# A change to a kernel

A Trainium2 kernel in Tile for eight cores. Each change is traced through the code before it is run; then its result is given, and at the end why.

## The inputs

From the reference program:

~~~python
D_MODEL = 1024
BATCH = 1
SEQ = 1024
DEPTH = 4
CTX_LEN = 256
GRID_W = 64
N_MIXERS = 3
WIDTH = D_MODEL
POOL_WINDOWS = (2, 4, 8, 16)
N_POOL_GROUPS = 4
POOL_GROUP = WIDTH // N_POOL_GROUPS
HEAD_DIM = 64
N_HEADS = WIDTH // HEAD_DIM
WIN_ROWS_MAX = 8
WIN_COLS = 16
CONV_WIDTH = 3
EPS = 1e-6
N_POOL_LAYERS = (DEPTH + 2) // 3
N_NA_LAYERS = (DEPTH + 1) // 3
N_CONV_LAYERS = DEPTH // 3
kernel_name = "hybrid_pool_natten_shortconv_dit"
_drawn_inputs = setup_float32
def setup_float32(seed: int = 0) -> dict:
    key = jax.random.key(0)
    ks = jax.random.split(key, 20)
    nrm = jax.random.normal
    d, w = D_MODEL, WIDTH
    return {
        "x": nrm(ks[0], (BATCH, SEQ, d), jnp.float32),
        "c": nrm(ks[1], (BATCH, d), jnp.float32),
        "ctx": nrm(ks[2], (BATCH, CTX_LEN, d), jnp.float32),
        "c_ctx": nrm(ks[3], (d,), jnp.float32),
        "norm_g": 1.0 + 0.02 * nrm(ks[4], (DEPTH, d), jnp.float32),
        "ada_w": 0.5 * d ** -0.5 * nrm(ks[5], (DEPTH, d, 3 * d), jnp.float32),
        "ada_b": 0.01 * nrm(ks[6], (DEPTH, 3 * d), jnp.float32),
        "pool_w_in": d ** -0.5 * nrm(ks[7], (N_POOL_LAYERS, d, 2 * w), jnp.float32),
        "pool_w_grp": POOL_GROUP ** -0.5 * nrm(ks[8], (N_POOL_LAYERS, N_POOL_GROUPS, POOL_GROUP, POOL_GROUP), jnp.float32),
        "pool_scale": 1.0 + 0.1 * nrm(ks[9], (N_POOL_LAYERS, w), jnp.float32),
        "pool_w_out": w ** -0.5 * nrm(ks[10], (N_POOL_LAYERS, w, d), jnp.float32),
        "na_w_in": d ** -0.5 * nrm(ks[11], (N_NA_LAYERS, d, 4 * w), jnp.float32),
        "na_rpb": 0.1 * nrm(ks[12], (N_NA_LAYERS, N_HEADS, 2 * WIN_ROWS_MAX - 1, 2 * WIN_COLS - 1), jnp.float32),
        "na_w_out": w ** -0.5 * nrm(ks[13], (N_NA_LAYERS, w, d), jnp.float32),
        "conv_w_in": d ** -0.5 * nrm(ks[14], (N_CONV_LAYERS, d, 4 * w), jnp.float32),
        "conv_dw": CONV_WIDTH ** -0.5 * nrm(ks[15], (N_CONV_LAYERS, CONV_WIDTH, w), jnp.float32),
        "conv_db": 0.01 * nrm(ks[16], (N_CONV_LAYERS, w), jnp.float32),
        "conv_w_out": w ** -0.5 * nrm(ks[17], (N_CONV_LAYERS, w, d), jnp.float32),
        "final_g": 1.0 + 0.02 * nrm(ks[18], (d,), jnp.float32),
    }
def setup_float32(seed=0):
    import zlib
    import numpy as np
    out = dict(_drawn_inputs(seed))
    spreads = {}
    factors = {'ctx': 2.981,
     'norm_g': 4.291,
     'ada_b': 3.778,
     'na_rpb': 8.0,
     'conv_db': 64.0,
     'final_g': 8.147}
    for name, (base, spread) in spreads.items():
        noise = np.random.default_rng([zlib.crc32(name.encode()), seed]).standard_normal(out[name].shape)
        drawn = base * np.exp(spread * noise) if base else spread * noise
        out[name] = __import__('jax').numpy.asarray(drawn.astype(out[name].dtype))
    for name, factor in factors.items():
        out[name] = (out[name] * factor).astype(out[name].dtype)
    return out
def setup_inputs():
    return {k: jnp.asarray(v).astype(jnp.bfloat16) for k, v in setup_float32(0).items()}
~~~

## The kernel

This version passes the check below. Parts that the changes do not touch are left out, as marked.

~~~python
import numpy as np
import ml_dtypes
import concourse.bass as bass
from concourse import mybir
from concourse.kernels.custom_comms.operand import get_peer_info
from concourse.libnrt import PhysicalAddress
BF = mybir.dt.bfloat16
H = mybir.dt.float16
F32 = mybir.dt.float32
ALU = mybir.AluOpType
ACTF = mybir.ActivationFunctionType
AX = mybir.AxisListType
GROUP = [list(range(8))]
EPS = 1e-6
WINDOWS = (2, 4, 8, 16)
NEG = -30000.0
def input_shard_spec():
    eight = ("core_a", "core_b", "hbm")
    return {
        "ada_w": (None, None, eight),
        "ada_b": (None, eight),
        "na_rpb": (None, eight, None, None),
    }
# ... lines 24 to 43 left out
def _mask_tables():
    col = np.full((128, 4, 32), NEG, np.float32)
    row = np.full((128, 12), NEG, np.float32)
    starts = (0, 8, 24, 32)
    for p in range(128):
        ri, c = (p % 64) // 16, p % 16
        for cb in range(4):
            q = cb * 16 + c
            lo = min(max(q - 8, 0), 48) - starts[cb]
            col[p, cb, lo:lo + 16] = 0.0
        row[p, ri:ri + 8] = 0.0
    return col, row
def _side_start(r):
    return 32 * r - 8 * ((r + 7) // 8) - 8 * (r // 7)
def _perm():
    m = np.zeros((128, 128), np.float32)
    for p in range(128):
        h, ri, c = p // 64, (p % 64) // 16, p % 16
        m[h * 64 + (3 - ri) * 16 + (15 - c), p] = 1.0
    return m
def _bf(a):
    return np.ascontiguousarray(a).astype(ml_dtypes.bfloat16)
def _h(a):
    return np.ascontiguousarray(a).astype(np.float16)
def _logical_cores(node):
    found = [PhysicalAddress.from_phys(i, node_id=node) for i in range(128)]
    return {pa.to_logical(): pa for pa in found}
def kernel(tc, ins, outs):
    nc = tc.nc
    out = outs[0][0]
    on_node = [_logical_cores(node) for node in range(4)]
    pe, dve, act, pool = nc.tensor, nc.vector, nc.scalar, nc.gpsimd
    mx, lx, rx = _pool_tables(1024, 128)
    mc, lc, rc = _pool_tables(256, 32)
    cmask, rmask = _mask_tables()
# ... lines 79 to 81 left out
    halo = np.zeros((8, 128, 4, 2, 8), np.float32)
    halo[:, 0:8, :, 1, :] = rx
    halo[:, 32:40, :, 0, :] = lx
    tab[:, :, 640:704] = halo.reshape(8, 128, 64)
# ... lines 86 to 103 left out
    with (
        tc.tile_pool(name="const", bufs=1) as cp,
        tc.tile_pool(name="wts", bufs=1) as wp,
        tc.tile_pool(name="acts", bufs=1) as ap_,
        tc.tile_pool(name="small", bufs=2) as sp,
        tc.tile_pool(name="dscr", bufs=1, space=bass.MemoryType.DRAM) as dp,
        tc.psum_pool(name="ps", bufs=2) as pp,
        tc.manual_schedule(engines={mybir.EngineType.PE, mybir.EngineType.Activation, mybir.EngineType.SP, mybir.EngineType.DVE, mybir.EngineType.Pool}),
    ):
        xin, cin = ins["x"][0], ins["ctx"][0]
        recent = []
        def wdma(dst, src, after=None):
            d = nc.sync.dma_start(out=dst, in_=src)
            sync = mybir.DependencyInfo(mybir.DependencyClass.Sync, mybir.DependencyReason.DATA)
            if len(recent) >= 5:
                tc.add_manual_dep(d.ins, recent[-5], sync, reason="bounded queue")
            if after is not None:
                tc.add_manual_dep(d.ins, after, sync, reason="behind the exchange")
            recent.append(d.ins.name)
        def load_ada(l, between=None, after=None):
            t = wp.tile([128, 8, 384], BF, name="ada", bufs=2)
            v = ins["ada_w"][l].rearrange("(k p) n -> p k n", p=128)
            for k in range(0, 8, 4):
                wdma(t[:, k:k + 4, :], v[:, k:k + 4, :], after)
                after = None
                if between is not None and k == 0:
                    between()
            return t
        ones = cp.tile([128, 128], H, name="ones")
        dve.memset(ones[:], 1.0)
        wz = ap_.tile([128, 512], BF, name="wz", tag="gs")
        dve.memset(wz[:], 0.0)
        hc0 = ap_.tile([128, 1024], BF, name="hc0", tag="hc")
        dve.memset(hc0[:], 0.0)
        ident = cp.tile([128, 128], H, name="ident")
        c_in = sp.tile([16, 128], BF, name="c_in", tag="p", bufs=6)
        ctan = sp.tile([128, 16], F32, name="ctan")
        nc.scalar.dma_start(out=c_in[0:8, :], in_=ins["c"][0].rearrange("(k q) -> k q", q=128))
        act.activation(ctan[:, 0:1], ones[:, 0:1], ACTF.Tanh)
        nc.scalar.dma_start(out=c_in[8:16, :], in_=ins["c_ctx"].rearrange("(k q) -> k q", q=128))
        nc.scalar.dma_start(out=ident[:], in_=ident_d[:, :])
        prm_a = sp.tile([44, 128], BF, name="prm_a", tag="p", bufs=6)
        nc.gpsimd.dma_start(out=prm_a[0:32, :], in_=ins["norm_g"].rearrange("l (k q) -> (l k) q", q=128))
        nc.gpsimd.dma_start(out=prm_a[32:44, :], in_=ins["ada_b"].rearrange("l (t q) -> (l t) q", q=128))
        p_pid = nc.gpsimd.partition_id()
        tabt = cp.tile([128, 864], H, name="tabt")
        nc.gpsimd.dma_start(out=tabt[:], in_=tab_d[bass.ds(p_pid * 128, 128), :])
        at_ = {}
        def own_index():
            p = nc.sync.partition_id()
            at_.update(own=p, next=(p + 1) % 8, prev=(p + 7) % 8, side=p * 32 - ((p + 7) // 8 + p // 7) * 8)
        ada0 = load_ada(0, own_index)
        sp_pid, s_next, s_prev = at_["own"], at_["next"], at_["prev"]
        xb = ap_.tile([128, 1024], BF, name="xb")
        nc.sync.dma_start(out=xb[:], in_=xin[bass.ds(sp_pid * 128, 128), :])
        nc.sync.dma_start(out=hc0[64:112, :], in_=cin[bass.ds(nc.s_assert_within(at_["side"], 0, 208, skip_runtime_bounds_check_because="the core index is below 8"), 48), :])
        nc.sync.dma_start(out=hc0[0:8, :], in_=xin[bass.ds(s_next * 128, 8), :])
        nc.sync.dma_start(out=hc0[32:40, :], in_=xin[bass.ds(s_prev * 128 + 120, 8), :])
        mhalf = cp.tile([128, 1], F32, name="mhalf")
        pool.memset(mhalf[:], -0.5)
        ceps = cp.tile([128, 1], F32, name="ceps")
        pool.memset(ceps[:], 1024 * EPS)
        def load_half(src, src0, after=None, free=0):
            t = wp.tile([128, 8, 1024], BF, name="w16", bufs=4)
            v = src.rearrange("(k p) n -> p k n", p=128)
            for s in range(0, 1024, 512):
                for k in range(0, 8, 2):
                    wdma(t[:, k:k + 2, s:s + 512], v[:, k:k + 2, src0 + s:src0 + s + 512], after if free == 0 else None)
                    free -= 1
            return t
        def load_wout(src, after=None):
            t = wp.tile([128, 8, 1024], BF, name="wout", bufs=2)
            v = src.rearrange("(k p) n -> p k n", p=128)
            for k in range(8):
                wdma(t[:, k:k + 1, :], v[:, k:k + 1, :], after)
                after = None
            return t
        def load_grp(j):
            t = wp.tile([128, 4, 2, 256], BF, name="wgrp", bufs=1)
            for g in range(0, 4, 2):
                wdma(t[:, g:g + 2].rearrange("p g k n -> p (g k) n"), ins["pool_w_grp"][j, g:g + 2].rearrange("g (k p) n -> p (g k) n", p=128))
            return t
        w0u = load_half(ins["pool_w_in"][0], 0)
        w0g = load_half(ins["pool_w_in"][0], 1024)
        prm_b = sp.tile([48, 128], BF, name="prm_b", tag="p", bufs=6)
        cb_ = ap_.tile([32, 1024], BF, name="cb_")
        rdram = dp.tile([2, 512], BF, name="rdram")
        mflat = ap_.tile([128, 392], BF, name="mflat", tag="recvk")
        restt = ap_.tile([128, 268], H, name="restt", tag="tG")
# ... lines 193 to 205 left out
        g0 = load_grp(0)
        ada1 = load_ada(1)
        wo0 = load_wout(ins["pool_w_out"][0])
        def warm(n, src, tag="s2"):
            ps = pp.tile([128, 512], F32, name="warm", tag=tag)
            for _ in range(n):
                pe.matmul(ps[:, 0:src.shape[1]], ones[:], src[:], start=True, stop=True)
        def condition():
            warm(6, wz)
            c_ps = pp.tile([128, 512], F32, name="mm")
            pe.matmul(c_ps[:, 0:16], c_in[:], ident[0:16, 0:16], start=True, stop=True)
            cpr = sp.tile([128, 16], F32, name="cpr")
            dve.tensor_copy(cpr[:], c_ps[:, 0:16])
            act.activation(ctan[:], cpr[:], ACTF.Tanh, scale=0.5)
            csl = sp.tile([128, 16], F32, name="csl")
            dve.scalar_tensor_tensor(csl[:], ctan[:], 1.0, cpr[:], op0=ALU.add, op1=ALU.mult)
            dve.tensor_scalar(cst[:].rearrange("p k w -> p w k"), csl[:].rearrange("p (w k) -> p w k", w=2), 0.5, None, op0=ALU.mult)
            warm(2, wz)
        cst = cp.tile([128, 8, 2], H, name="cst")
        prm = cp.tile([128, 92], F32, name="prm")
        hprm = cp.tile([128, 48], F32, name="hprm")
        def params(src, p0, p1):
            ps = pp.tile([128, 512], F32, name="pt")
            pe.matmul(ps[:, 0:p1 - p0], src[:], ident[0:p1 - p0, 0:p1 - p0], start=True, stop=True)
            dve.tensor_copy(prm[:, p0:p1], ps[:, 0:p1 - p0])
        def mod_part(l, wt, send, i, before_add=None, tag="pt"):
            ps = pp.tile([128, 512], F32, name="mp", tag=tag)
            for t in range(3):
                for k in range(8):
                    pe.matmul(ps[:, 2 * t:2 * t + 2], wt[:, k, t * 128:(t + 1) * 128], cst[:, k, :], start=k == 0, stop=k == 7)
            if before_add is not None:
                before_add()
            dve.tensor_tensor(
                send[:, i * 6:(i + 1) * 6].rearrange("p (t w) -> p t w", w=2),
                ps[:, 0:6].rearrange("p (t w) -> p t w", w=2),
                prm[:, 32 + 3 * l:35 + 3 * l].unsqueeze(2).broadcast_to([128, 3, 2]),
                op=ALU.add,
            )
        def mod_share(layers, send):
            m = len(layers) * 6
            allm = sp.tile([128, 8, 18], F32, name="mall", tag=f"mall{layers[0]}", bufs=1)
# ... lines 247 to 249 left out
            def take():
                out_ = {}
                for i, l in enumerate(layers):
                    md = cp.tile([128, 24, 2], F32, name=f"md{l}")
                    dve.tensor_copy(md[:].rearrange("p (R t) w -> p R (t w)", t=3), allm[:, :, i * 6:(i + 1) * 6])
                    out_[l] = {}
                    for w in range(2 if l < 2 else 1):
                        a = cp.tile([128, 8], F32, name=f"a{l}{w}")
                        dve.scalar_tensor_tensor(a[:], md[:, 8:16, w], 1.0, prm[:, 8 * l:8 * l + 8], op0=ALU.add, op1=ALU.mult)
                        out_[l][w] = (a, md[:, 0:8, w], md[:, 16:24, w])
                return out_
            return take
        def gate_eye(gcol):
            dg = sp.tile([128, 8, 128], H, name="dg", bufs=1)
            pool.tensor_tensor(dg[:], ident[:].unsqueeze(1).broadcast_to([128, 8, 128]), gcol.unsqueeze(2).broadcast_to([128, 8, 128]), op=ALU.mult)
            return dg
        def gate_row(l, w, gcol, dg=None):
            rows = 128 if w == 0 else 32
            dg = dg or gate_eye(gcol)
            gt = ap_.tile([rows, 1024], H, name=f"gate{l}{w}", tag=f"gate{l if w == 0 else 2}", bufs=1)
            gp = pp.tile([128, 1024], F32, name="s2")
            for hh in range(2):
                pe.matmul(gp[0:rows, hh * 512:(hh + 1) * 512], ones[:, 0:rows], dg[:, hh * 4:(hh + 1) * 4, :].rearrange("p a b -> p (a b)"), start=True, stop=True)
            act.copy(gt[:], gp[0:rows, :])
            return gt
        SEGS = ((0, 512), (512, 768), (768, 1024))
        def rms(src, rows, name, segs=((0, 1024),), aside=None):
            junk = sp.tile([128, 1024], BF, name="junk", bufs=1)
            ss = sp.tile([rows, 3], F32, name="ss" + name)
            r = sp.tile([rows, 1], F32, name="rs" + name)
            for i, (c0, c1) in enumerate(segs):
                act.activation(junk[0:rows, c0:c1], src[:, c0:c1], ACTF.Square, accum_out=ss[:, i:i + 1])
                if aside is not None:
                    aside(c0, c1)
            if len(segs) == 1:
                dve.tensor_scalar(ss[:, 0:1], ss[:, 0:1], 1024 * EPS, None, op0=ALU.add)
            else:
                dve.scalar_tensor_tensor(ss[:, 1:2], ss[:, 0:1], 1024 * EPS, ss[:, 1:2], op0=ALU.add, op1=ALU.add)
                dve.tensor_tensor(ss[:, 0:1], ss[:, 1:2], ss[:, 2:3], op=ALU.add)
            pool.tensor_tensor(r[:], ss[:, 0:1], mhalf[0:rows, :], op=ALU.pow)
            return r
        def act_table(func):
            act.activation(sp.tile([128, 1], F32, name="dummy")[:], ones[:, 0:1], func)
        def root(parts, name, mean=False):
            junk = sp.tile([128, 1024], BF, name="junk", bufs=1)
            ss = sp.tile([128, 4], F32, name="ss" + name)
            for i, ((c0, c1), v) in enumerate(zip(SEGS, parts)):
                act.activation(junk[:, c0:c1], v, ACTF.Square, scale=1 / 32 if mean else 1.0, accum_out=ss[:, i:i + 1])
                if i == 1:
                    dve.scalar_tensor_tensor(ss[:, 1:2], ss[:, 0:1], EPS if mean else 1024 * EPS, ss[:, 1:2], op0=ALU.add, op1=ALU.add)
                yield i
            act.activation(ss[:, 3:4], ss[:, 2:3], ACTF.Sqrt, bias=ss[:, 1:2])
            r = sp.tile([128, 1], F32, name="rs" + name)
            dve.reciprocal(r[:], ss[:, 3:4])
            yield r
        def root_of(x):
            return list(root([x[:, a:b] for a, b in SEGS], "x"))[-1]
        def exchange_edges(x, eb):
            sends = [(x[0:8, :], eb[0:8]), (x[120:128, :], eb[32:40])]
            with tc.collective(replica_groups=GROUP, shared_outs=[v for _, v in sends], sems=len(sends)) as cc:
                for (src, v), sm in zip(sends, cc.sems):
                    inc = cc.remote_dma_broadcast_einops(v, src, remote_sem=sm, repeat="R p f -> S p R f")
                    cc.wait_inc(sm, inc, acquire=[v])
        def take_edges(hc, eb):
            for off, slot in ((0, v_next), (32, v_prev)):
                dve.tensor_copy(hc[off:off + 8, :], eb[off:off + 8, bass.ds(slot, 1), :].rearrange("p a f -> p (a f)"))
        def ends(v, n):
            return bass.AP(v.tensor, v.offset, [list(v.ap[0]), [n, 4], [n - 8, 2], [1, 8]])
        def pool_layer(j, x, c, hc, mods, wu, wgt, wg, wo, eb=None, after_u=None, within_g=None, fold=None, fold_late=None):
            nt = 160 if c is not None else 128
            tx = ap_.tile([128, 640], H, name="tx", tag="tx")
            hw = 224 if c is not None else 64
            th_ = ap_.tile([128, hw], H, name="thx", tag="sendq" if c is not None else "thx")
            if c is not None:
                first_mods()
                take0 = mod_share([0], send0)
            if c is None:
                rx = root_of(x)
                dve.tensor_scalar(tx[:, 512:640], tabt[:, 512:640], rx[:], None, op0=ALU.mult)
            else:
                rx = rms(x, 128, "x")
                dve.tensor_scalar(tx[:], tabt[:, 0:640], rx[:], None, op0=ALU.mult)
            if c is not None:
                rh = rms(hc, 128, "h")
                mods.update(take0()[0])
                (ac, bc, _) = mods[1]
                dve.tensor_scalar(th_[:], tabt[:, 640:640 + hw], rh[:], None, op0=ALU.mult)
                small_loads()
            (ax, bx, _) = mods[0]
            hD = ap_.tile([128, 8, 4, nt], H, name="hD", tag="big1")
            hI = ap_.tile([128, 8, nt], H, name="hI", tag="tA")
            mixed_in = ap_.tile([128, 8, nt], H, name="uD", tag="tB")
            gs = ap_.tile([128, 8, nt], H, name="gs")
            at = ap_.tile([128, 8, nt], H if j == 0 else BF, name="at")
            if c is None:
                xr = ap_.tile([128, 1024], H, name="xr", tag="xb")
                dve.tensor_scalar(xr[:], x[:], rx[:], None, op0=ALU.mult)
                exchange_edges(xr, eb)
                dve.tensor_scalar(tx[:, 0:512], tabt[:, 0:512], rx[:], None, op0=ALU.mult)
                fold()
            def stage_i():
                for k in range(8):
                    ks = slice(k * 128, (k + 1) * 128)
                    t = pp.tile([128, 512], F32, name="ti", tag="pt" if k % 2 else "s2")
                    pe.matmul(t[:, 0:128], x[:, ks], tx[:, 512:640], start=True, stop=True, skip_group_check=True)
                    if k % 2 or c is not None:
                        dve.tensor_scalar(hI[:, k, 0:128], t[:, 0:128], ax[:, k:k + 1], bx[:, k:k + 1], op0=ALU.mult, op1=ALU.add)
                    else:
                        act.activation(hI[:, k, 0:128], t[:, 0:128], ACTF.Identity, bias=bx[:, k:k + 1], scale=ax[:, k:k + 1])
            def stage_d():
                for k in range(8):
                    ks = slice(k * 128, (k + 1) * 128)
                    t = pp.tile([128, 512], F32, name="td", tag="s2" if k % 2 else "pt" if c is None else "mm")
                    xd = t[:, 0:512].rearrange("p (g t) -> p g t", g=4)
                    pe.matmul(t[:, 0:512], x[:, ks], tx[:, 0:512], start=True, stop=False, skip_group_check=True)
                    if c is not None:
                        ti = pp.tile([128, 512], F32, name="ti", tag="pt")
                        pe.matmul(ti[:, 0:128], x[:, ks], tx[:, 512:640], start=True, stop=True, skip_group_check=True)
                        pe.matmul(ti[:, 256:512], x[:, ks], wz[:, 0:256], start=True, stop=True, skip_group_check=True)
                    pe.matmul(ends(xd, 128), hc[:, ks], th_[:, 0:64] if c is not None else tabt[:, 640:704], start=False, stop=True, skip_group_check=True)
                    if k % 2 if c is None else k in (2, 5):
                        dve.tensor_scalar(hD[:, k, :, 0:128], xd, ax[:, k:k + 1], None, op0=ALU.mult)
                    else:
                        act.activation(hD[:, k, :, 0:128], xd, ACTF.Identity, scale=ax[:, k:k + 1])
                    if c is not None:
                        dve.tensor_scalar(hI[:, k, 0:128], ti[:, 0:128], ax[:, k:k + 1], bx[:, k:k + 1], op0=ALU.mult, op1=ALU.add)
            def side_d(k):
                ks = slice(k * 128, (k + 1) * 128)
                tq = pp.tile([128, 512], F32, name="pt")
                pe.matmul(tq[:, 0:160], hc[:, ks], th_[:, 64:224], start=True, stop=True, skip_group_check=True)
                cd = tq[:, 0:128].rearrange("p (g t) -> p g t", g=4)
                dve.tensor_scalar(hD[:, k, :, 128:160], cd, ac[:, k:k + 1], None, op0=ALU.mult)
                dve.tensor_scalar(hI[:, k, 128:160], tq[:, 128:160], ac[:, k:k + 1], bc[:, k:k + 1], op0=ALU.mult, op1=ALU.add)
            def stage_u():
                for g in range(4):
                    ps = pp.tile([128, 512], F32, name="mm")
                    for e in range(2):
                        n = 2 * g + e
                        for k in range(8):
                            pe.matmul(ps[:, e * 128:(e + 1) * 128], wu[:, k, n * 128:(n + 1) * 128], hD[:, k, g, 0:128], start=k == 0, stop=k == 7)
                        if c is not None:
                            side_d(n)
                    act.copy(mixed_in[:, 2 * g:2 * g + 2, 0:128], ps[:, 0:256].rearrange("p (a t) -> p a t", a=2))
            def side_u():
                ps = pp.tile([128, 512], F32, name="mm")
                for n in range(8):
                    for k in range(8):
                        pe.matmul(ps[:, n * 32:(n + 1) * 32], wu[:, k, n * 128:(n + 1) * 128], hD[:, k, n // 2, 128:160], start=k == 0, stop=k == 7)
                act.copy(mixed_in[:, :, 128:160], ps[:, 0:256].rearrange("p (a t) -> p a t", a=8))
            def stage_g(within, groups=range(4), between=None):
                for g in groups:
                    within(g)
                    ps = pp.tile([128, 512], F32, name="mm")
                    for e in range(2):
                        n = 2 * g + e
                        for k in range(8):
                            pe.matmul(ps[:, e * nt:(e + 1) * nt], wgt[:, k, n * 128:(n + 1) * 128], hI[:, k, :], start=k == 0, stop=k == 7)
                        if e == 0 and between is not None:
                            between()
                    th = sp.tile([128, 2 * nt], F32, name="th")
                    act.activation(th[:], ps[:, 0:2 * nt], ACTF.Tanh, scale=0.5)
                    dve.scalar_tensor_tensor(gs[:, 2 * g:2 * g + 2, :].rearrange("p a t -> p (a t)"), th[:], 1.0, ps[:, 0:2 * nt], op0=ALU.add, op1=ALU.mult)
            def mix(g):
                ps2 = pp.tile([128, 512], F32, name="ym", tag="mm" if g % 2 else "pt")
                for e in range(2):
                    for cc_ in range(2):
                        pe.matmul(ps2[:, e * nt:(e + 1) * nt], wg[:, g, cc_, e * 128:(e + 1) * 128], mixed_in[:, 2 * g + cc_, :], start=cc_ == 0, stop=cc_ == 1)
                for e in range(2):
                    n = 2 * g + e
                    dve.scalar_tensor_tensor(at[:, n, :], ps2[:, e * nt:(e + 1) * nt], hprm[:, 8 * j + n:8 * j + n + 1], gs[:, n, :], op0=ALU.mult, op1=ALU.mult)
            def mix_out(wo, keep=None):
                y = [pp.tile([128, 512], F32, name="y", tag=tag) for tag in ("s2", "s2", "pt")]
                def part(ns, q):
                    (a, b) = SEGS[q]
                    for n in ns:
                        pe.matmul(y[q][:, 0:b - a], at[:, n, 0:128], (wf0 if q and keep is None else wo)[:, n, a:b], start=n == 0 and keep is None, stop=n == 7)
                if keep is not None:
                    for q, (a, b) in enumerate(SEGS):
                        pe.matmul(y[q][:, 0:b - a], ident[:], keep[:, a:b], start=True, stop=False)
                mix(1)
                mix(2)
                for q in range(3):
                    part(range(2), q)
                mix(3)
                if keep is None:
                    fold_copy(dve, (6, 7))
                for q in range(3):
                    part(range(2, 8), q)
                return y
            if c is None:
                stage_i()
                act_table(ACTF.Tanh)
                stage_g(lambda g: take_edges(hc, eb) if g == 2 else None, range(3))
                stage_g(lambda g: None, (3,), stage_d)
                fold_late()
                stage_u()
                mix(0)
            else:
                stage_d()
                stage_u()
                after_u()
                stage_g(lambda g: (side_u() if g == 1 else None, within_g(g), mix(0) if g == 3 else None))
            return at, mix_out(wo, x if c is None else None)
        def out_proj(at, wo, late=False):
            parts = [pp.tile([128, 512], F32, name="y", tag=tag) for tag in ("s2", "mm", "pt")]
            every_n = range(8)
            order = [(0, range(6)), (1, range(6)), (2, range(2)), (0, (6, 7)), (1, (6, 7)), (2, range(2, 8))] if late else [(q, every_n) for q in range(3)]
            for q, ns in order:
                (a, b) = SEGS[q]
                for n in ns:
                    pe.matmul(parts[q][:, 0:b - a], at[:, n, 0:128], wo[:, n, a:b], start=n == 0, stop=n == 7)
            return parts
        def side_out(at, wo):
            y = pp.tile([128, 1024], F32, name="s2")
            for n in range(8):
                for k in range(8):
                    pe.matmul(y[:, n * 32:(n + 1) * 32], wo[:, k, n * 128:(n + 1) * 128], at[:, k, 128:160], start=k == 0, stop=k == 7)
            return y[:, 0:256].rearrange("p (k t) -> p k t", k=8)
        def residual(y, gate, src, rows, folded=()):
            xn_ = ap_.tile([rows, 1024], H, name=f"res{rows}", tag="resx" if rows == 128 else "tV", bufs=2 if rows == 128 else 1)
            for (a, b), ps in zip(SEGS, y):
                if (a, b) in folded:
                    dve.tensor_tensor(xn_[:, a:b], ps[0:rows, 0:b - a], src[:, a:b], op=ALU.add)
                    continue
                tmp = sp.tile([128, 512], H, name="rtmp")
                dve.tensor_tensor(tmp[0:rows, 0:b - a], ps[0:rows, 0:b - a], gate[:, a:b], op=ALU.mult)
                dve.tensor_tensor(xn_[:, a:b], tmp[0:rows, 0:b - a], src[:, a:b], op=ALU.add)
            return xn_
        def fold_gate(eng, wo, gate, ks, a, b):
            for k in ks:
                eng.tensor_tensor(wo[:, k, a:b], wo[:, k, a:b], gate[:, a:b], op=ALU.mult)
        mods0 = {}
        send0 = sp.tile([128, 18], F32, name="msend", bufs=2)
        def first_mods():
            condition()
            mod_part(0, ada0, send0, 0, lambda: params(prm_a, 0, 44))
            warm(5, wz)
            warm(1, xb[:, 0:512])
        sendm = sp.tile([128, 18], F32, name="msend", bufs=2)
        rmaskt = cp.tile([128, 12], H, name="rmaskt")
        joff = (8, 0, 0, -8)
        Tall = ap_.tile([128, 4, 28, 32], BF, name="Tall")
        T0, T1, T3 = Tall[:, :, 0:8, :], Tall[:, :, 8:20, :], Tall[:, :, 20:28, :]
        gates0 = {}
        side = {}
        def after_u():
            params(prm_b, 44, 92)
            dve.tensor_scalar(hprm[:], prm[:, 44:92], 0.5, None, op0=ALU.mult)
            ps = pp.tile([128, 512], F32, name="pt")
            for k in range(8):
                pe.matmul(ps[:, k * 32:(k + 1) * 32], cb_[:, k * 128:(k + 1) * 128], ident[0:32, 0:32], start=True, stop=True)
            side["cT"] = ap_.tile([128, 8, 32], H, name="cT", tag="gate2")
            act.copy(side["cT"][:].rearrange("p k t -> p (k t)"), ps[:, 0:256])
        bt = {}
        def bias_sum():
            mps = pp.tile([128, 512], F32, name="pt")
            pe.matmul(mps[:, 0:392], restt[:, 0:128], mflat[:], start=True, stop=True)
            mtab = ap_.tile([128, 392], F32, name="mtab", tag="recvv")
            act.copy(mtab[:], mps[:, 0:392])
            bt["m"] = mtab
            pool.tensor_copy(rmaskt[:], restt[:, 256:268])
        def bias_table(cbs):
            mtab = bt["m"]
            cmaskt = restt[:, 128:256].rearrange("p (a b) -> p a b", a=4)
            for cb in cbs:
                def mview(i0, n):
                    o = 8 + joff[cb] + i0 * 31
                    m = mtab[:]
                    return bass.AP(m.tensor, m.offset + o, [list(m.ap[0]), [31, n], [1, 32]])
                cm = cmaskt[:, cb, :].unsqueeze(1).broadcast_to([128, 12, 32])
                pool.tensor_tensor(T1[:, cb], mview(0, 12), cm, op=ALU.add)
                pool.tensor_tensor(T0[:, cb], mview(4, 8), cm[:, 0:8], op=ALU.add)
                pool.tensor_tensor(T3[:, cb], mview(0, 8), cm[:, 0:8], op=ALU.add)
        later = []
        wf0 = wp.tile([128, 8, 1024], H, name="wout", bufs=2)
        def fold_copy(eng, ks):
            for k in ks:
                eng.tensor_tensor(wf0[:, k, 512:1024], wo0[:, k, 512:1024], gates0[0][:, 512:1024], op=ALU.mult)
        def within_g(g):
# ... lines 529 to 532 left out
            if g == 2:
                mod_part(1, ada1, sendm, 0)
                later.append(mod_share([1], sendm))
                bias_sum()
                fold_copy(dve, range(3))
                bias_table((0,))
                fold_copy(pool, (4, 5))
                bias_table((1, 2))
        at, y = pool_layer(0, xb, cb_, hc0, mods0, w0u, w0g, g0, wo0, None, after_u, within_g)
        wq = load_half(ins["na_w_in"][0], 0)
        wk = load_half(ins["na_w_in"][0], 1024)
        wv = load_half(ins["na_w_in"][0], 2048)
        wg = load_half(ins["na_w_in"][0], 3072)
        act_table(ACTF.Sqrt)
        x1 = residual(y, gates0[0], xb, 128, SEGS[1:])
        mods = {}
        def scaled_eye(r, rows, name):
            t = ap_.tile([rows, rows], H, name="se" + name, tag="tx" if rows == 128 else "thx")
            dve.tensor_scalar(t[:], tabt[0:rows, 512:512 + rows], r[:], None, op0=ALU.mult)
            return t
        hT = ap_.tile([128, 8, 160], H, name="hT")
        r1 = root_of(x1)
        yc = side_out(at, wo0)
        ex = scaled_eye(r1, 128, "x")
        warm(3, x1[:, 0:512])
        mods.update(later[0]())
        cr = sp.tile([32, 2], F32, name="cr", bufs=1)
        crd = sp.tile([32, 32], H, name="crd", bufs=1)
        crow = {}
        def ctx_scale():
            ps = pp.tile([128, 512], F32, name="pt")
            for k in range(8):
                pe.matmul(ps[0:32, 0:1], csq[:, k * 32:(k + 1) * 32], ones[:, 0:1], start=k == 0, stop=k == 7)
            act.activation(cr[:, 0:1], ps[0:32, 0:1], ACTF.Sqrt, bias=ceps[0:32, :])
            dve.reciprocal(cr[:, 1:2], cr[:, 0:1])
        def ctx_spread():
            dve.tensor_scalar(crd[:], tabt[0:32, 512:544], cr[:, 1:2], None, op0=ALU.mult)
            crow[0] = pp.tile([128, 512], F32, name="pt")
            pe.matmul(crow[0][:, 0:32], ones[0:32, :], crd[:], start=True, stop=True)
        def hidden(w, src, e, c0, n):
            (a, b, _) = mods[1][w]
            for k in range(8):
                ks = slice(k * 128, (k + 1) * 128)
                ps = pp.tile([128, 512], F32, name="hd", tag="pt" if k % 2 else ("mm", "s2")[k // 2 % 2])
                pe.matmul(ps[:, 0:n], src[:, ks], e[:], start=True, stop=True)
                if k % 2:
                    dve.tensor_scalar(hT[:, k, c0:c0 + n], ps[:, 0:n], a[:, k:k + 1], b[:, k:k + 1], op0=ALU.mult, op1=ALU.add)
                else:
                    act.activation(hT[:, k, c0:c0 + n], ps[:, 0:n], ACTF.Identity, bias=b[:, k:k + 1], scale=a[:, k:k + 1])
        hidden(0, x1, ex, 0, 128)
        warm(2, x1[:, 0:512], "mm")
        c1 = ap_.tile([128, 8, 32], H, name="c1", tag="tV")
        spread = lambda v: v.unsqueeze(2).broadcast_to([128, 8, 32])
        ctmp = sp.tile([128, 512], H, name="rtmp")
        ctv = ctmp[:, 0:256].rearrange("p (k t) -> p k t", k=8)
        dve.tensor_tensor(ctv, yc, spread(mods0[1][2]), op=ALU.mult)
        dve.tensor_tensor(c1[:], ctv, side["cT"][:], op=ALU.add)
        csq = sp.tile([128, 1024], BF, name="junk", bufs=1)
        act.activation(csq[:, 0:256], c1[:].rearrange("p k t -> p (k t)"), ACTF.Square)
        def proj(wt, nt, scale, send, hooks={}, late={}):
            for n in range(0, 8, 2):
                hooks.get(n, lambda: None)()
                ps = pp.tile([128, 512], F32, name="mm")
                for e in range(2):
# ... lines 597 to 599 left out
                if (n // 2) % 2:
                    act.mul(dst, ps[:, 0:2 * nt], scale)
                else:
                    dve.tensor_scalar(dst, ps[:, 0:2 * nt], scale, None, op0=ALU.mult)
                late.get(n, lambda: None)()
        def to_heads(send, recv, cc, sem):
            inc = cc.remote_dma_broadcast_einops(recv[:], send[:], remote_sem=sem, rearrange="R p S f -> S p R f")
            cc.wait_inc(sem, inc, acquire=[recv[:]])
        def hidden_ctx():
            (a, b, _) = mods[1][1]
            hc1 = hT[:, :, 128:160]
            dve.tensor_tensor(hc1, c1[:], crow[0][:, 0:32].unsqueeze(1).broadcast_to([128, 8, 32]), op=ALU.mult)
            dve.tensor_tensor(hc1, hc1, spread(a[:]), op=ALU.mult)
            dve.tensor_tensor(hc1, hc1, spread(b), op=ALU.add)
        bias_table((3,))
        QB = ap_.tile([128, 16, 128], H, name="QB", tag="big1")
        pool.memset(QB[:], 0.0)
        vT = ap_.tile([128, 8, 160], H, name="recvv")
        kT = ap_.tile([128, 8, 160], H, name="recvk")
        qT = ap_.tile([128, 8, 128], H, name="recvq")
        sv_ = ap_.tile([128, 8, 160], H, name="sendv", tag="tA")
        sk_ = ap_.tile([128, 8, 160], H, name="sendk", tag="tB")
        sq_ = ap_.tile([128, 8, 128], H, name="sendq")
        gs = ap_.tile([128, 8, 160], H, name="gs")
        th_ins = {}
        def gate_proj(n):
            ps = pp.tile([128, 512], F32, name="mm")
            for e in range(2):
                for k in range(8):
                    pe.matmul(ps[:, e * 128:(e + 1) * 128], wg[:, k, (n + e) * 128:(n + e + 1) * 128], hT[:, k, 0:128], start=k == 0, stop=k == 7)
            th = sp.tile([128, 256], F32, name="th4", tag="th")
            th_ins[n] = act.activation(th[:], ps[:, 0:256], ACTF.Tanh, scale=0.5)
            return lambda: dve.scalar_tensor_tensor(gs[:, n:n + 2, 0:128], th[:].rearrange("p (a t) -> p a t", a=2), 1.0, ps[:, 0:256].rearrange("p (a t) -> p a t", a=2), op0=ALU.add, op1=ALU.mult)
        def tok4(t, r0, nrow, c0, w):
            v = t[:, r0 // 2:(r0 + nrow) // 2, 0:128].rearrange("p r (s c) -> p r s c", s=2)
            return v[:, :, :, c0:c0 + w]
        starts = (0, 8, 24, 32)
        qrows = qT[:].rearrange("p r (s c) -> p (r s) c", s=2)
        def spread_q(h, eng):
            for rb in range(4):
                src = qrows[h * 64:(h + 1) * 64, rb * 4:(rb + 1) * 4, :].rearrange("p r (b c) -> p b r c", b=4)
                dst = QB[h * 64:(h + 1) * 64, rb * 4:(rb + 1) * 4, h * 64:(h + 1) * 64].rearrange("p b (r c) -> p b r c", r=4)
                eng.tensor_copy(dst, src)
        V = ap_.tile([128, 18, 128], H, name="V", tag="tV")
        vG = ap_.tile([128, 18, 128], H, name="vG", tag="tG")
        def regroup_v():
            pool.tensor_copy(vG[:, 16:18, :].rearrange("p a (r c) -> p (a r) c", c=32), vT[:, :, 128:160])
            for cb in range(4):
                (dve if cb < 3 else pool).tensor_copy(
                    vG[:, cb * 4:cb * 4 + 4, :].rearrange("p g (r c) -> p (g r) c", r=4).rearrange("p (a b) c -> p a b c", b=2),
                    tok4(vT, 0, 16, starts[cb], 32),
                )
        def values_ready(a0, a1):
            ps = pp.tile([128, 512], F32, name="mm")
            for a in range(a0, a1):
                pe.matmul(ps[:, (a - a0) * 128:(a - a0 + 1) * 128], vG[:, a, :], ident[:], start=True, stop=True)
            (dve.tensor_copy if a0 in (0, 8) else act.copy)(V[:, a0:a1, :].rearrange("p a t -> p (a t)"), ps[:, 0:(a1 - a0) * 128])
        oT = ap_.tile([128, 16, 64], H, name="oT", tag="xb")
# ... lines 658 to 662 left out
        def scores(d):
            rb, cb, lw = d["rb"], d["cb"], d["lw"]
            s = pp.tile([128, 1024], F32, name="s2")
            loc = s[:, 512 - lw:512]
            q = QB[:, rb * 4 + cb, :]
            pe.matmul(loc, ident[:], d["tab"][:, cb].rearrange("p r j -> p (r j)"), start=True, stop=False)
            pe.matmul(loc, q, tok4(kT, d["kr0"], d["nr"], starts[cb], 32), start=False, stop=True)
            pe.matmul(s[:, 512:768], q, kT[:, :, 128:160], start=True, stop=True)
            sv = s[:, 512 - lw:768]
            nm = sp.tile([128, 1], F32, name="nm", bufs=3)
            d["red"] = dve.tensor_reduce(nm[:], sv, axis=AX.X, op=ALU.max, negate=True)
            d["sv"], d["nm"] = sv, nm
        def weigh(d):
            lw, sv, nm = d["lw"], d["sv"], d["nm"]
            d["p"] = sp.tile([128, 640], H, name="p", bufs=6)
            d["sm"] = sp.tile([128, 1], F32, name="sm", bufs=6)
            return act.activation(d["p"][:, 0:lw + 256], sv, ACTF.Exp, bias=nm[:], accum_out=d["sm"][:])
        def normalise(d):
            rc_ = sp.tile([128, 1], F32, name="rc_", bufs=6)
            dve.reciprocal(rc_[:], d["sm"][:])
            p = d["p"][:, 0:d["lw"] + 256]
            (pool if d["rb"] * 4 + d["cb"] < 14 else dve).tensor_scalar(p, p, rc_[:], 0.5, op0=ALU.mult, op1=ALU.mult)
        def turn(d):
            pT = sp.tile([128, 5, 128], H, name="pT", bufs=3)
            pt = pp.tile([128, 1024], H, name="pt")
            n = d["nch"] * 128
            for c in range(d["nch"]):
                pe.transpose(pt[:, c * 128:(c + 1) * 128], d["p"][:, c * 128:(c + 1) * 128], ident[:])
            (act.copy if d["cb"] % 2 else dve.tensor_copy)(pT[:].rearrange("p a t -> p (a t)")[:, 0:n], pt[:, 0:n])
            d["pT"] = pT
        pair = {}
        def values(d):
            cb, nch, nl = d["cb"], d["nch"], d["nl"]
            if cb % 2 == 0:
                pair["o"] = pp.tile([128, 512], F32, name="mm")
            o = pair["o"][:, cb % 2 * 128:cb % 2 * 128 + 128]
            for c in range(nch):
                vt = V[:, cb * 4 + d["kr0"] // 4 + c, :] if c < nl else V[:, 16 + c - nl, :]
                pe.matmul(o, vt, d["pT"][:, c, :], start=c == 0, stop=c == nch - 1)
        def gather(d):
            rb, cb = d["rb"], d["cb"]
            if cb % 2 == 0:
                return
            for h in range(2):
                hs = slice(h * 64, (h + 1) * 64)
                src = pair["o"][hs, 0:256].rearrange("p (e q) -> p e q", e=2)[:, :, hs].rearrange("p e (r c) -> p r e c", r=4)
                dst = oT[hs, rb * 4:(rb + 1) * 4, (cb - 1) * 16:(cb + 1) * 16].rearrange("p r (e c) -> p r e c", e=2)
                dve.tensor_copy(dst, src)
        loads = {}
        def score(i):
            scores(tiles[i])
            weigh(tiles[i])
        with tc.collective(replica_groups=GROUP, shared_outs=[kT[:], qT[:]], sems=2) as cc:
            proj(wq, 128, 0.125, sq_, {2: ctx_scale, 4: lambda: (ctx_spread(), hidden_ctx())})
            dg1 = gate_eye(mods[1][0][2])
            to_heads(sq_, qT, cc, cc.sems[0])
            for cb in range(4):
                dve.tensor_tensor(T1[:, cb], T1[:, cb], rmaskt[:].unsqueeze(2).broadcast_to([128, 12, 32]), op=ALU.add)
            act_table(ACTF.Exp)
            proj(wk, 160, 1.0, sk_)
            spread_q(1, pool)
            spread_q(0, dve)
            to_heads(sk_, kT, cc, cc.sems[1])
        with tc.collective(replica_groups=GROUP, shared_outs=[vT[:]], sems=1) as cc:
            gate1 = gate_row(1, 0, mods[1][0][2], dg1)
            proj(wv, 160, 1.0, sv_, late={2: lambda: score(0), 4: lambda: scores(tiles[1])})
            to_heads(sv_, vT, cc, cc.sems[0])
            ex0 = weigh(tiles[1]).ins.name
        normalise(tiles[0])
        ada2, ada3 = load_ada(2, after=ex0), load_ada(3)
        wo1 = load_wout(ins["na_w_out"][0], ex0)
        score(2)
# ... lines 735 to 745 left out
        for i in range(5, 21):
# ... lines 747 to 770 left out
            if i == 17:
                fold_gate(pool, wo1, gate1, range(2), 512, 1024)
                mod_part(2, ada2, sendm, 0, tag="s2")
            if i == 19:
                mod_part(3, ada3, sendm, 1, tag="s2")
        assert valued == 16
        gate_proj(2)()
# ... lines 778 to 783 left out
        oA = ap_.tile([128, 8, 128], H, name="oA", tag="cb_")
# ... lines 785 to 787 left out
        take23 = mod_share([2, 3], sendm)
        fold_gate(pool, wo1, gate1, range(2, 4), 512, 1024)
        at = ap_.tile([128, 8, 160], H, name="at")
        for n in range(0, 8, 4):
            if n:
                part()
            got = dve.tensor_tensor(at[:, n:n + 4, 0:128], oA[:, n:n + 4, :], gs[:, n:n + 4, 0:128], op=ALU.mult)
        fold_gate(dve, wo1, gate1, range(4, 8), 512, 1024)
        wcv = load_half(cw, 2048, got.ins.name)
        wo2 = load_wout(ins["conv_w_out"][0])
        wo3 = load_wout(ins["pool_w_out"][1])
        y = out_proj(at, wo1)
        act_table(ACTF.Sqrt)
        x2 = residual(y, gate1, x1, 128, SEGS[1:])
        warm(8, x2[:, 0:512])
# ... lines 803 to 805 left out
        hT = ap_.tile([128, 8, 130], H, name="hT2", tag="hT")
        (a, b, _) = mods[2][0]
        for k in range(8):
            ks = slice(k * 128, (k + 1) * 128)
            ps = pp.tile([128, 512], F32, name="hd", tag="pt" if k % 2 else "s2")
            pe.matmul(ps[:, 0:128], x2[:, ks], ex[:], start=True, stop=True)
            if k % 2:
                dve.tensor_scalar(hT[:, k, 1:129], ps[:, 0:128], a[:, k:k + 1], b[:, k:k + 1], op0=ALU.mult, op1=ALU.add)
            else:
                act.activation(hT[:, k, 1:129], ps[:, 0:128], ACTF.Identity, bias=b[:, k:k + 1], scale=a[:, k:k + 1])
        act_table(ACTF.Tanh)
        es = sp.tile([128, 2, 8], H, name="es", bufs=1)
        dve.tensor_copy(es[:, 0, :], hT[:, :, 1])
        dve.tensor_copy(es[:, 1, :], hT[:, :, 128])
        eb = ap_.tile([128, 10, 16], H, name="eb")
        pool.memset(eb[:, 0, :], 0.0)
        pool.memset(eb[:, 9, :], 0.0)
        with tc.collective(replica_groups=GROUP, shared_outs=[eb[:, 1:9, :]], sems=1) as cc:
            inc = cc.remote_dma_broadcast_einops(eb[:, 1:9, :], es[:].rearrange("p a k -> p (a k)"), remote_sem=cc.sems[0], repeat="R p f -> S p R f")
            cc.wait_inc(cc.sems[0], inc, acquire=[eb[:, 1:9, :]])
        bgs = ap_.tile([128, 8, 128], BF, name="bgs", tag="recvq")
        for n in range(0, 8, 2):
            ps = pp.tile([128, 512], F32, name="mm")
# ... lines 829 to 833 left out
            th = sp.tile([128, 256], F32, name="th2", tag="th")
            act.activation(th[:], ps[:, 0:256], ACTF.Tanh, scale=0.5)
            g2 = sp.tile([128, 256], F32, name="g2", tag="rtmp")
            dve.scalar_tensor_tensor(g2[:], th[:], 1.0, ps[:, 0:256], op0=ALU.add, op1=ALU.mult)
            if n == 2:
                gate2 = gate_row(2, 0, mods[2][0][2])
            if n == 4:
                gate3 = gate_row(3, 0, mods[3][0][2])
            dve.tensor_tensor(bgs[:, n:n + 2, :].rearrange("p a t -> p (a t)"), g2[:], ps[:, 256:512], op=ALU.mult)
            if n == 6:
                fold_gate(dve, wo2, gate2, range(2), 512, 1024)
            if n == 2:
                dve.tensor_copy(hT[:, :, 0], eb[:, bass.ds(v_pid, 1), 8:16].rearrange("p a k -> p (a k)"))
                dve.tensor_copy(hT[:, :, 129], eb[:, bass.ds(v_pid + 2, 1), 0:8].rearrange("p a k -> p (a k)"))
        hc = ap_.tile([128, 1024], H, name="hc")
        pool.memset(hc[:], 0.0)
        at = ap_.tile([128, 8, 160], BF, name="at")
        cvs = {}
        def conv_taps(n):
            cv = cvs.pop(n)
            t1 = sp.tile([128, 128], F32, name="t1", tag="p", bufs=6)
            wcol = lambda t: hprm[:, 16 + t * 8 + n:16 + t * 8 + n + 1]
            act.activation(t1[:], cv[:, 1:129], ACTF.Identity, bias=hprm[:, 40 + n:41 + n], scale=wcol(1))
            dve.scalar_tensor_tensor(t1[:], cv[:, 0:128], wcol(0), t1[:], op0=ALU.mult, op1=ALU.add)
            dve.scalar_tensor_tensor(t1[:], cv[:, 2:130], wcol(2), t1[:], op0=ALU.mult, op1=ALU.add)
            (pool if n < 6 else dve).tensor_tensor(at[:, n, 0:128], t1[:], bgs[:, n, :], op=ALU.mult)
        for n in range(8):
            ps = pp.tile([128, 512], F32, name="pt" if n % 2 else "mm")
            for e in range(2):
                wt = wcv if e else wcc
                for k in range(8):
                    pe.matmul(ps[:, e * 130:(e + 1) * 130], wt[:, k, n * 128:(n + 1) * 128], hT[:, k, :], start=k == 0, stop=k == 7)
            cg = sp.tile([128, 130], F32, name="cg", tag="p", bufs=6)
            act.copy(cg[:], ps[:, 0:130])
            cv = sp.tile([128, 130], F32, name="cv", tag="p", bufs=6)
            dve.tensor_tensor(cv[:], cg[:], ps[:, 130:260], op=ALU.mult)
            cvs[n] = cv
            if n:
                conv_taps(n - 1)
            if n < 6:
                fold_gate(dve, wo2, gate2, (n + 2,), 512, 1024)
        conv_taps(7)
        fold_gate(pool, wo3, gate3, range(4), 512, 1024)
        y = out_proj(at, wo2, True)
        act_table(ACTF.Sqrt)
        x3 = residual(y, gate2, x2, 128, SEGS[1:])
        warm(8, x3[:, 0:512])
        eb3 = wp.tile([128, 8, 1024], H, name="w16", bufs=4)
        w3g = load_half(ins["pool_w_in"][1], 1024)
        g3 = load_grp(1)
        w3u = load_half(ins["pool_w_in"][1], 0)
        fing = ap_.tile([128, 1024], BF, name="fing", tag="recvv")
        nc.sync.dma_start(out=fing[:], in_=ins["final_g"][:].partition_broadcast(128))
        at, y = pool_layer(1, x3, None, hc, mods[3], w3u, w3g, g3, wo3, eb3, fold=lambda: fold_gate(pool, wo3, gate3, range(8), 0, 512), fold_late=lambda: fold_gate(dve, wo3, gate3, range(4, 8), 512, 1024))
        xf = ap_.tile([128, 1024], F32, name="xf", tag="big1")
        act_table(ACTF.Sqrt)
        steps = root([ps[:, 0:c1 - c0] for (c0, c1), ps in zip(SEGS, y)], "x", True)
        for (c0, c1), ps in zip(SEGS, y):
# ... lines 892 to 894 left out
        fin = ap_.tile([128, 1024], BF, name="fin", tag="recvk")
        dve.tensor_scalar(fin[:, 0:640], xf[:, 0:640], r[:], None, op0=ALU.mult)
        act.mul(fin[:, 640:1024], xf[:, 640:1024], r[:])
        every = wp.tile([128, 8, 1024], BF, name="w16", bufs=4)
        rows = out.rearrange("(r p) f -> p r f", p=128)
# ... lines 900 to 914 left out
~~~

## The check

Each version is built for the chip and then run in the instruction-level simulator with its race detector on. The run must end, and the outputs must be finite and agree with the reference within bounds. A version can fail by a data race, a semaphore race, a deadlock, NaN or inf, wrong values, a read of memory that it has not written, or a refusal by the build. The simulator fills memory that was never written with NaN and refuses most reads of bytes that still belong to an earlier tile. Tile gives a tile its slot at its first write; tiles of one tag take their slots in the order in which the code first writes them, while other ready work may be reordered; a deadlock over slots is found when the kernel is built.

## Change 1, to the kernel above

~~~diff
--- before.py
+++ after.py
@@ -152,7 +152,8 @@
         def own_index():
             p = nc.sync.partition_id()
             at_.update(own=p, next=(p + 1) % 8, prev=(p + 7) % 8, side=p * 32 - ((p + 7) // 8 + p // 7) * 8)
-        ada0 = load_ada(0, own_index)
+        ada0 = load_ada(0)
+        own_index()
         sp_pid, s_next, s_prev = at_["own"], at_["next"], at_["prev"]
         xb = ap_.tile([128, 1024], BF, name="xb")
         nc.sync.dma_start(out=xb[:], in_=xin[bass.ds(sp_pid * 128, 128), :])
@@ -345,7 +346,6 @@
                 xr = ap_.tile([128, 1024], H, name="xr", tag="xb")
                 dve.tensor_scalar(xr[:], x[:], rx[:], None, op0=ALU.mult)
                 exchange_edges(xr, eb)
-                dve.tensor_scalar(tx[:, 0:512], tabt[:, 0:512], rx[:], None, op0=ALU.mult)
                 fold()
             def stage_i():
                 for k in range(8):
@@ -438,6 +438,7 @@
                 return y
             if c is None:
                 stage_i()
+                dve.tensor_scalar(tx[:, 0:512], tabt[:, 0:512], rx[:], None, op0=ALU.mult)
                 act_table(ACTF.Tanh)
                 stage_g(lambda g: take_edges(hc, eb) if g == 2 else None, range(3))
                 stage_g(lambda g: None, (3,), stage_d)
@@ -482,7 +483,8 @@
         send0 = sp.tile([128, 18], F32, name="msend", bufs=2)
         def first_mods():
             condition()
-            mod_part(0, ada0, send0, 0, lambda: params(prm_a, 0, 44))
+            params(prm_a, 0, 44)
+            mod_part(0, ada0, send0, 0)
             warm(5, wz)
             warm(1, xb[:, 0:512])
         sendm = sp.tile([128, 18], F32, name="msend", bufs=2)
@@ -854,9 +856,10 @@
             t1 = sp.tile([128, 128], F32, name="t1", tag="p", bufs=6)
             wcol = lambda t: hprm[:, 16 + t * 8 + n:16 + t * 8 + n + 1]
             act.activation(t1[:], cv[:, 1:129], ACTF.Identity, bias=hprm[:, 40 + n:41 + n], scale=wcol(1))
-            dve.scalar_tensor_tensor(t1[:], cv[:, 0:128], wcol(0), t1[:], op0=ALU.mult, op1=ALU.add)
-            dve.scalar_tensor_tensor(t1[:], cv[:, 2:130], wcol(2), t1[:], op0=ALU.mult, op1=ALU.add)
-            (pool if n < 6 else dve).tensor_tensor(at[:, n, 0:128], t1[:], bgs[:, n, :], op=ALU.mult)
+            taps = pool if n == 6 else dve
+            taps.scalar_tensor_tensor(t1[:], cv[:, 0:128], wcol(0), t1[:], op0=ALU.mult, op1=ALU.add)
+            taps.scalar_tensor_tensor(t1[:], cv[:, 2:130], wcol(2), t1[:], op0=ALU.mult, op1=ALU.add)
+            (pool if n < 7 else dve).tensor_tensor(at[:, n, 0:128], t1[:], bgs[:, n, :], op=ALU.mult)
         for n in range(8):
             ps = pp.tile([128, 512], F32, name="pt" if n % 2 else "mm")
             for e in range(2):
~~~

### Trace

1. The hunks in order.
 - Hunk 1: `ada0 = load_ada(0, own_index)` becomes `load_ada(0)` followed by `own_index()`. It touches the SP queue order, the dict `at_` and the SP registers.
 - Hunk 2: the scaling `tx[:, 0:512]` leaves its place after `exchange_edges(xr, eb)` and before `fold()`, in the layer with `c is None`.
 - Hunk 3: the same line reappears after `stage_i()` and before `act_table(ACTF.Tanh)`.
 - Hunk 4: `params(prm_a, 0, 44)` moves from the `before_add` callback to before `mod_part(0, ...)`. It touches PSUM tag "pt" (bufs 2) and `prm[:, 0:44]`.
 - Hunk 5: in `conv_taps` the two tap operations go to Pool for n == 6, and the product for n == 6 goes from DVE to Pool. It touches `t1`, `cv`, `hprm`, `bgs`, `at`, and tag "p" (bufs 6).

2. Hunk 1. In `load_ada`, k takes 0 and 4; `between` ran after the k = 0 DMA. Now both DMAs are issued first, then `own_index()` runs `nc.sync.partition_id()` and fills `own`, `next`, `prev`, `side`. The first reader is `sp_pid, s_next, s_prev = at_["own"], at_["next"], at_["prev"]`, on the line after the call. Are all keys present? `at_.update(own=..., next=..., prev=..., side=...)` runs just before, and `at_["side"]` is read later, in the hc0 load. The ada DMAs use static addresses, `v[:, k:k + 4, :]`, so they need no register. `recent` gets the same two names in the same order, because `own_index` calls no `wdma`. Only register work moves past one DMA; the `at_` keys close this hunk.

3. Hunks 2 and 3, the consumers. `tx` for layer 3 is allocated with tag "tx", bufs 1. Its first write is `dve.tensor_scalar(tx[:, 512:640], tabt[:, 512:640], rx[:], None, op0=ALU.mult)`, which stays before everything. Does `stage_i` read the columns whose write moved? It uses `rhs = tx[:, 512:640]` in `pe.matmul(t[:, 0:128], x[:, ks], tx[:, 512:640], ...)` for k = 0, 3 and 7 alike, so it does not read 0:512. The reader of 0:512 is `stage_d`, `pe.matmul(t[:, 0:512], x[:, ks], tx[:, 0:512], start=True, stop=False, ...)`. It runs as `between` in `stage_g(lambda g: None, (3,), stage_d)`, two lines below the new place. The write precedes the read in the traced order, so Tile records the read after write.

4. Sources of the moved line. `rx = root_of(x)` allocates the rsx tile [128, 1] in `sp` with bufs 2 under name "rsx". Could another "rsx" recycle the slot before the moved read? The names come from `rms(x, 128, "x")` in layer 0, `root_of(x1)`, an omitted use near x2, this one, and the final `root(..., "x", True)`. The final one is created after `pool_layer` returns, and none lies between the old and the new place. `tabt` is a `cp` constant. Nor can the slot of `tx` pass to another tile: the other users of tag "tx" are the `scaled_eye` tiles, and these come earlier.

5. Does the moved line block DVE or form a cycle? Under `manual_schedule` DVE keeps the written order. Before: scale, then `fold`, which is on Pool (`fold_gate(pool, wo3, gate3, range(8), 0, 512)`), then the odd k of `stage_i`. Now: the odd k evacuations, then the scale. The scale waits on `rx` and on earlier readers of `tx` only, all of them done without help from anything after it. In `stage_i` each `t` tile on "s2" or "pt" is read by Act (even k) or DVE (odd k), neither waiting on the scale. The PE's `stage_d` waits on a DVE instruction that sits ahead of its own evacuations. `take_edges` at g == 2 writes `hc` on DVE after the scale; that wait on the exchange no longer matters to the scale, which is earlier. The order of the two DVE writes to disjoint columns of `tx` is irrelevant.

6. Hunk 4, values. `params` writes `prm[:, 0:44]`; `mod_part` reads `prm[:, 32 + 3 * l:35 + 3 * l]`, for l = 0 columns 32 to 34, in the DVE add. The write was before the add through `before_add`; now it is before the matmuls too. `src` is `prm_a`, 44 rows filled by two gpsimd DMAs (0:32 and 32:44), issued early. `ident[0:44, 0:44]` has a DMA on the Act queue. Both were read before as well.

7. Hunk 4, PSUM slots. Before: "mp" took a "pt" slot at its first matmul, then the tile of `params`, named "pt", took the other. Now the `params` tile is first written first, then "mp". With 2 bufs each gets its own bank; the params slot is released by `dve.tensor_copy(prm[:, p0:p1], ...)`, "mp" by the add. On DVE the copy precedes the add. The PE now waits on `prm_a` DMAs before the 24 mod matmuls; do those DMAs depend on PE? They are gpsimd DMAs into tag "p" (bufs 6): `c_in`, `prm_a`, `prm_b` take 3 of 6 slots early, so no slot wait arises. PE then needs `cst`, written by DVE in `condition()`, which is ahead of everything. `before_add` defaults to None and `if before_add is not None` skips it. No cycle.

8. Hunk 5, operands. For n == 6, `taps` is `pool`. Legality: GPSIMD cannot access PSUM, as the Trainium skill's page "PSUM — Partial Sum Buffer" states. Is `cv` in PSUM? `cv = sp.tile([128, 130], F32, name="cv", tag="p", bufs=6)` is SBUF; the PSUM read is in `dve.tensor_tensor(cv[:], cg[:], ps[:, 130:260], ...)`. `t1` is SBUF, `hprm` is a `cp` tile, `bgs` and `at` are `ap_`. So no PSUM operand occurs.

9. Is the instruction itself legal on Pool? Elsewhere Pool runs `tensor_tensor`, `tensor_scalar`, `tensor_copy`, `memset` and `pow`; no printed line runs `scalar_tensor_tensor` on it. `scalar_tensor_tensor` is used on DVE throughout. The Trainium skill does not say that Pool lacks it; its GPSIMD page describes the cores as software-programmed and lists `TENSOR_TENSOR` among their operations. Operands are all float32 with a [128, 1] scalar from `hprm`, and Pool already takes a [128, 1] pointer scalar in `normalise`: `(pool if ...).tensor_scalar(p, p, rc_[:], 0.5, ...)`. This question stays open as a residual refusal risk, as nothing printed shows the build accepting the operation on this engine.

10. Hunk 5, ordering. Trips: n = 1 runs `conv_taps(0)`, taps on DVE and product on Pool, as before. n = 4 runs `conv_taps(3)`, likewise unchanged. n = 7 runs `conv_taps(6)`: Act writes `t1`, Pool runs two in-place updates, Pool multiplies by `bgs[:, 6, :]` into `at[:, 6, 0:128]`. After the loop `conv_taps(7)` keeps its taps and its product on DVE, since `n == 6` and `n < 7` are both false. Act to Pool and DVE to Pool (for `cv`) are cross-engine dependencies that Tile waits on. Do the Pool cores race with each other? The skill's GPSIMD page warns that consecutive Pool instructions do not synchronise the cores, but only for reads of partitions another core wrote. Here every operand covers partitions 0 to 127 in place, so core 3 reads 48 to 63, which it wrote itself.

11. Slots of tag "p", 6 buffers. From n = 6 the first writes run cg6, cv6, t1 of 5, cg7, cv7, t1 of 6, then t1 of 7 as the seventh. It needs one freed slot, and cg6 gives its slot up after its last reader, the DVE product forming cv6. That never waits on Pool's new work. t1 of 5 is read by Pool's product and sits in another slot. No cycle.

12. Downstream of n = 6. `fold_gate(pool, wo3, gate3, range(4), 512, 1024)` follows on the Pool queue and is delayed only. `out_proj(at, wo2, True)` reads `at[:, 6]` in the `(0, (6, 7))` parts and in `range(2, 8)` of the third; the Pool write is traced before it, so PE waits. Values: same operations, order of `op0`/`op1` and dtypes, with the arithmetic in float32 tiles.

13. Weighing. Hunk 1 has its keys in place, hunks 2 and 3 keep write before read, hunk 4 writes `prm` earlier with two separate PSUM slots. The riskiest new access is `taps.scalar_tensor_tensor` on Pool for n == 6: its memory is settled by `cv = sp.tile(...)`, all SBUF, and its ordering by Tile's waits. The ranked remaining fault is a build refusal of that operation on Pool, possible but unsupported. The forecast is a pass.

Verdict before the run: it passes the check (chance of passing: 86 in 100).

### Result

The version was refused by the build.

~~~text
ValueError: I-2325: Engine Pool is invalid for TensorScalarPtr instruction. Must be DVE. A scalar_tensor_tensor runs only on the Vector engine (DVE), and the compiler refuses the program. Use nc.vector.scalar_tensor_tensor
~~~

## Trying a fix

The message refuses `scalar_tensor_tensor` on engine Pool: it is built as `TensorScalarPtr` and must run on DVE. Step 9 left exactly this question open. The change's line `taps = pool if n == 6 else dve` sets it off: at n = 7 the loop calls `conv_taps(6)`, so both `taps.scalar_tensor_tensor` lines are issued on Pool. Every other printed `scalar_tensor_tensor` is on `dve`. A repair that keeps the taps of n == 6 on Pool has to compute `cv * wcol + t1` for both outer taps with operations that Pool accepts. Pool already runs `tensor_scalar` with a [128, 1] pointer in `normalise`, and `tensor_tensor` in many places. Splitting each tap into those two keeps the work of n == 6 on Pool, where a return of `taps` to `dve` would undo that aim. The product needs scratch, since `cv` is read twice at overlapping columns.

~~~diff
--- before.py
+++ after.py
@@ -857,7 +857,12 @@
             wcol = lambda t: hprm[:, 16 + t * 8 + n:16 + t * 8 + n + 1]
             act.activation(t1[:], cv[:, 1:129], ACTF.Identity, bias=hprm[:, 40 + n:41 + n], scale=wcol(1))
-            taps = pool if n == 6 else dve
-            taps.scalar_tensor_tensor(t1[:], cv[:, 0:128], wcol(0), t1[:], op0=ALU.mult, op1=ALU.add)
-            taps.scalar_tensor_tensor(t1[:], cv[:, 2:130], wcol(2), t1[:], op0=ALU.mult, op1=ALU.add)
+            if n == 6:
+                t2 = sp.tile([128, 128], F32, name="t2", tag="p", bufs=6)
+                for tap in (0, 2):
+                    pool.tensor_scalar(t2[:], cv[:, tap:tap + 128], wcol(tap), None, op0=ALU.mult)
+                    pool.tensor_tensor(t1[:], t1[:], t2[:], op=ALU.add)
+            else:
+                dve.scalar_tensor_tensor(t1[:], cv[:, 0:128], wcol(0), t1[:], op0=ALU.mult, op1=ALU.add)
+                dve.scalar_tensor_tensor(t1[:], cv[:, 2:130], wcol(2), t1[:], op0=ALU.mult, op1=ALU.add)
             (pool if n < 7 else dve).tensor_tensor(at[:, n, 0:128], t1[:], bgs[:, n, :], op=ALU.mult)
         for n in range(8):
~~~

Pool no longer gets the refused operation. `t2` needs 512 bytes per partition inside a tag "p" slot already sized by `p` at 1280, so no space is added. It and `t1` of 7 each take a slot that an earlier tile of the tag has given up; Pool waits on nothing behind the write of `t1` of 7, so no cycle forms. Separate float32 rounding is negligible. The remaining risk is a fault that the refusal hid, which weighs little. Chance of passing: 90 in 100.

The patched version passed the check.

The run confirms that the build accepts the split taps on Pool and that the outputs stay within bounds; the patched version was not run on a chip. The patch cures the fault. It gives up the fused operation for block 6, at the price of four Pool instructions instead of two and one more tag "p" tile. No other printed `scalar_tensor_tensor` needs mending.

## Why change 1 failed

The build accepts `scalar_tensor_tensor` on the Vector engine alone, and the message names the engine and no operand. The rule comes from the message. Before the change both outer taps were written `dve.scalar_tensor_tensor`, for every block, and only the closing `tensor_tensor` of blocks 0 to 5 went to Pool, so no printed line met the rule's refusal.

On a chip. The build refuses this version, so no program exists and nothing reaches a chip.

The trace in hindsight. Step 9 asked the right question and left it open, which was right; it noted that "no printed line runs `scalar_tensor_tensor` on it". The example that it set against this, `tensor_scalar` with `rc_[:]` in `normalise`, is weak evidence. `normalise` shows an operation with one tensor input, not a second tensor operand added to it. Step 13 went wrong: it called the refusal "possible but unsupported", although step 9's own observation spoke for it, and put the pass first. What `normalise` does support is the first half of the form that the patched version uses: a `tensor_scalar` on Pool, there followed by a separate `tensor_tensor`, which other printed lines run on Pool.

The printed code held a hint, not proof: every printed `scalar_tensor_tensor` in the kernel is on `dve`, while `tensor_tensor`, `tensor_scalar`, `tensor_copy` and `memset` appear on Pool, and the old `conv_taps` sent only its final `tensor_tensor` there.

Step 8 holds, but memory legality did not settle operation legality. Step 10's "core 3 reads 48 to 63" holds too, for operands that start at partition 0. Three details are off without touching the verdict. Step 5 says that the wait of `take_edges` on the exchange "no longer matters to the scale", but the scale stood ahead of `take_edges` before the change too, so that wait never held it. Step 3 places the `stage_d` call "two lines below the new place", but `act_table(ACTF.Tanh)` and the first `stage_g` call stand between, so it is three lines below. Step 4 names only the `scaled_eye` tiles as other users of tag "tx", but the `tx` tile of layer 0 carries that tag too; it also comes earlier, so the conclusion holds.

To carry over. When a change moves an instruction to another engine, check that this very operation is allowed there, apart from its memories and scalar form: `scalar_tensor_tensor` must be on DVE, even where Pool accepts `tensor_tensor` and `tensor_scalar`.
